# A change to a kernel

A Trainium2 kernel in Tile. Each change is traced through the code before it is run; then its result is given, and at the end why.

## The inputs

From the reference program:

~~~python
D_MODEL = 1024
BATCH = 1
SEQ = 2048
DEPTH = 2
CHUNK = 64
TM_HEAD = 64
TM_WIDTH = D_MODEL // 2
TM_HEADS = TM_WIDTH // TM_HEAD
TM_DECAY_RANK = 64
TM_AICL_RANK = 64
TM_LN_EPS = 64e-5
SC_WIDTH = D_MODEL // 2
SC_KERNEL = 3
CF_WIDTH = D_MODEL // 2
CF_KERNEL = 31
SSD_HEAD = 64
SSD_WIDTH = D_MODEL // 2
SSD_HEADS = SSD_WIDTH // SSD_HEAD
SSD_STATE = 128
SSD_GROUPS = 2
SSD_HPG = SSD_HEADS // SSD_GROUPS
SSD_CONV = 4
SSD_XBC = SSD_WIDTH + 2 * SSD_GROUPS * SSD_STATE
TM_COLS = 4 * TM_WIDTH + TM_DECAY_RANK + TM_AICL_RANK
SC_COLS = 4 * SC_WIDTH
EVEN_COLS = TM_COLS + SC_COLS
CF_COLS = 3 * CF_WIDTH
SSD_COLS = SSD_WIDTH + SSD_XBC + SSD_HEADS
ODD_COLS = CF_COLS + SSD_COLS
NORM_EPS = 1e-6
kernel_name = "hybrid_rwkv7_shortconv_conformer_ssd_trunk"
_first_inputs = setup_inputs
_narrow_inputs = setup_inputs
~~~

The reference program's inputs, by name, type and shape:

~~~text
x: float32 [1, 2048, 1024]
c: float32 [1, 1024]
ada_w: float32 [2, 1024, 3072]
ada_b: float32 [2, 3072]
norm_pre: float32 [2, 1024]
norm_post: float32 [2, 1024]
ev_w_in: float32 [1, 1024, 4224]
ev_w_out: float32 [1, 1024, 1024]
tm_mu: float32 [1, 2176]
tm_w0: float32 [1, 512]
tm_w2: float32 [1, 64, 512]
tm_a0: float32 [1, 512]
tm_a2: float32 [1, 64, 512]
tm_k_k: float32 [1, 8, 64]
tm_k_a: float32 [1, 8, 64]
tm_r_k: float32 [1, 8, 64]
tm_lnx_g: float32 [1, 512]
tm_lnx_b: float32 [1, 512]
sc_conv_w: float32 [1, 3, 512]
od_w_in: float32 [1, 1024, 3080]
od_w_out: float32 [1, 1024, 1024]
cf_conv_w: float32 [1, 31, 512]
cf_conv_b: float32 [1, 512]
cf_ln_g: float32 [1, 512]
cf_ln_b: float32 [1, 512]
ssd_conv_w: float32 [1, 4, 1024]
ssd_conv_b: float32 [1, 1024]
ssd_dt_bias: float32 [1, 8]
ssd_a_log: float32 [1, 8]
ssd_d: float32 [1, 8]
ssd_norm_g: float32 [1, 512]
~~~

## The kernel

This version passes the check below. Parts that the changes do not touch are left out, as marked.

~~~python
from contextlib import ExitStack
import numpy as np
import concourse.bass as bass
import concourse.tile as tile
from concourse import mybir
from concourse._compat import with_exitstack
F32 = mybir.dt.float32
F32R = mybir.dt.float32r
BF16 = mybir.dt.bfloat16
AF = mybir.ActivationFunctionType
ALU = mybir.AluOpType
AX = mybir.AxisListType
PSUM = bass.MemoryType.PSUM
DRAM = bass.MemoryType.DRAM
P = 128
D = 1024
KT = D // P
HALF = 1024
BL = 512
CH = 64
# ... lines 21 to 27 stand in the diff
_OFF = {}
_n = 0
for _name, _w in _COLS:
    _OFF[_name] = (_n, _n + _w)
    _n += _w
NCOL = _n
_CONST = [("ident", 128), ("maskbd", 128), ("onesbd", 128), ("tri", 128), ("parity", 2), ("xinit", 512)]
# ... lines 35 to 40 left out
def host_constants():
    c = np.zeros((P, NCONST + 512), np.float32)
    i = np.arange(P)
    c[:, slice(*_COFF["ident"])] = np.eye(P)
    s, t = i[:, None] % CH, np.arange(CH)[None, :]
    c[:, slice(*_COFF["maskbd"])] = np.concatenate([s < t, s <= t], 1)
    c[:, slice(*_COFF["onesbd"])] = i[:, None] // CH == i[None, :] // CH
    c[:, slice(*_COFF["tri"])] = i[:, None] <= i[None, :]
    dup = (i % 32) // 16
    c[:, slice(*_COFF["parity"])] = dup[:, None] == np.arange(2)[None, :]
    x = np.zeros((P, 16, 32), np.float32)
    for j in range(16):
        x[i, j, 2 * j + dup] = 1.0
    c[:, slice(*_COFF["xinit"])] = x.reshape(P, 512)
    return c
class Job:
    def __init__(self, load, evac, pre=None, mm=None):
        self.load, self.evac, self.pre, self.mm = load, evac, pre, mm
class Trunk:
# ... lines 60 to 89 stand in the diff
    def cst(self, name):
        lo, hi = _COFF[name]
        return self.cc[:, lo:hi]
    def setup(self):
        nc, I = self.nc, self.I
        self.cp = self.const.tile([P, NCOL], F32, name="cp")
        nc.sync.dma_start(out=self.cp, in_=I["cols"])
# ... lines 97 to 103 stand in the diff
            n[0] += w
            return d[:, n[0] - w:n[0]]
        V = nc.vector
        self.omu = take(17)
        V.tensor_scalar(out=self.omu, in0=self.col("mu"), scalar1=-1.0, scalar2=1.0, op0=ALU.mult, op1=ALU.add)
        self.hw0, self.ha0 = take(4), take(4)
        V.tensor_scalar(out=self.hw0, in0=self.col("w0"), scalar1=0.5, scalar2=None, op0=ALU.mult)
        V.tensor_scalar(out=self.ha0, in0=self.col("a0"), scalar1=0.5, scalar2=None, op0=ALU.mult)
        self.hka, self.omhka = take(4), take(4)
        V.tensor_scalar(out=self.hka, in0=self.col("k_a"), scalar1=0.5, scalar2=None, op0=ALU.mult)
        V.tensor_scalar(out=self.omhka, in0=self.col("k_a"), scalar1=-0.5, scalar2=1.0, op0=ALU.mult, op1=ALU.add)
        self.nkk = take(4)
        V.tensor_scalar(out=self.nkk, in0=self.col("k_k"), scalar1=-1.0, scalar2=None, op0=ALU.mult)
        self.lnxg8 = take(4)
        V.tensor_scalar(out=self.lnxg8, in0=self.col("lnx_g"), scalar1=8.0, scalar2=None, op0=ALU.mult)
        self.hsdb = take(8)
        V.tensor_scalar(out=self.hsdb, in0=self.col("sd_b"), scalar1=0.5, scalar2=None, op0=ALU.mult)
        self.hcfg, self.hcflb = take(4), take(4)
        V.tensor_scalar(out=self.hcfg, in0=self.col("cf_g"), scalar1=0.5, scalar2=None, op0=ALU.mult)
        V.tensor_scalar(out=self.hcflb, in0=self.col("cf_lb"), scalar1=0.5, scalar2=None, op0=ALU.mult)
        self.carry = self.const.tile([P, 17 + 8], F32, name="carry")
        V.memset(self.carry, 0.0)
        self.ones = self.const.tile([P, P], F32, name="ones")
# ... lines 127 to 163 stand in the diff
        for hb in range(2):
            ps = self.tr.tile([P, BL], F32, name="tr")
# ... lines 166 to 174 stand in the diff
        self.nc.scalar.copy(out=hi, in_=raw)
        (eng or self.nc.gpsimd).tensor_tensor(out=lo, in0=raw, in1=hi.bitcast(F32), op=ALU.subtract)
    def load_w(self, src, eng=None):
        r = self.raw(src)
        w = []
        for z in range(2):
            t = self.wp.tile([P, 2, BL], F32R, name="w")
            self.split(t[:, 0], t[:, 1], r[:, z * BL:(z + 1) * BL], eng)
            w.append(t)
        return lambda i, k: w[k // 4][:, i, (k % 4) * P:(k % 4 + 1) * P]
    def proj(self, ps, w, a):
        n = 0
        for k in range(KT):
            for i, j in ((0, 0), (0, 1), (1, 0)):
                self.nc.tensor.matmul(ps, lhsT=w(i, k), rhs=a[:, j, k * BL:(k + 1) * BL],
                                      start=(k == 0 and i + j == 0), stop=(k == KT - 1 and i == 1))
# ... lines 191 to 292 stand in the diff
        p = self.st
        self.SC = p.tile([P, 16, 2, P], F32, name="SC")
        self.AR = p.tile([P, 16, P], F32, name="AR")
        self.BKT = p.tile([P, 16, 2, CH], F32, name="BKT")
        self.UV = p.tile([P, 16, 2, CH], F32, name="UV")
        self.scal = p.tile([P, 16, 2], F32, name="scal")
# ... lines 299 to 309 left out
    def mixed(self, ps, ti, tag, bufs=1):
        nc = self.nc
        q = self.t.tile([P, BL + 1], F32, name="q", bufs=2)
        nc.scalar.activation(out=q[:, 1:BL + 1], in_=ps, func=AF.Copy, scale=self.col("mu", ti, ti + 1))
        nc.gpsimd.tensor_copy(q[:, 0:1], self.carry[:, ti:ti + 1])
        nc.gpsimd.tensor_copy(self.carry[:, ti:ti + 1], q[:, BL:BL + 1])
# ... lines 316 to 322 stand in the diff
        def evac_wda(bl, ps):
            self.wda[bl] = self.mixed(ps, 16, "wda", 2)
            A.activation(out=self.wda[bl][0:64], in_=self.wda[bl][0:64], func=AF.Tanh)
        jobs = [Job(W(16), evac_wda)]
# ... lines 327 to 333 stand in the diff
        t = self.t
        mult, add = ALU.mult, ALU.add
        R = (slice(0, 64), slice(64, 128))
        mask = self.cst("maskbd")
        pc = slice(p, p + 1)
        c3 = lambda ap: ap.rearrange("p (c t) -> p c t", t=CH)
        Pt, PI, E, kf, BK, bv, sg = ([None, None] for _ in range(7))
        cs = [slice(0, 8), slice(8, 16)]
        w2 = [None]
        def decay(bl):
            if bl == 0:
                w2[0] = t.tile([P, P], F32, name="w2a2")
                nc.sync.dma_start(out=w2[0], in_=self.I["w2a2"][:, p * P:(p + 1) * P])
            ps = self.tr.tile([P, BL], F32, name="tr")
            TE.matmul(ps, lhsT=w2[0][R[0]], rhs=self.wda[bl][R[0]], start=True, stop=True)
            lw = t.tile([P, BL], F32, name="tA")
            A.activation(out=lw, in_=ps, func=AF.Tanh, scale=0.5, bias=self.hw0[:, pc])
            V.tensor_scalar(out=lw, in0=lw, scalar1=-DECAY, scalar2=-DECAY, op0=mult, op1=add)
            V.tensor_tensor_scan(out=lw, data0=self.reset, data1=lw, initial=0.0, op0=mult, op1=add)
            ps = self.tr.tile([P, BL], F32, name="tr")
            TE.matmul(ps, lhsT=w2[0][R[1]], rhs=self.wda[bl][R[1]], start=True, stop=True)
            th = t.tile([P, BL], F32, name="tD", bufs=2)
            A.activation(out=th, in_=ps, func=AF.Tanh, scale=0.5, bias=self.ha0[:, pc])
            pt = t.tile([P, 8, CH + 1], F32, name="tP", bufs=2)
# ... lines 358 to 360 left out
            A.activation(out=pi, in_=lw, func=AF.Exp, scale=-1.0)
# ... lines 362 to 365 left out
        def evac_k(bl, ps):
            while self.chain_done < (bl + 1) * 8:
                self.tick()
# ... lines 369 to 373 left out
            bk = BK[bl] = t.tile([P, 8, P], F32, name="BK", bufs=2)
# ... lines 375 to 379 left out
            self.bg.append(norm(bl, kap))
        def norm(bl, kap):
            ps = self.tr.tile([P, 4, 2, CH], F32, name="tr")
            for q in range(4):
                TE.transpose(out=ps[:, q].rearrange("p r n -> p (r n)"), in_=kap[:, q * P:(q + 1) * P], identity=self.ident)
            yield
            sq = t.tile([P, 4, 2, CH], F32, name="tA")
            A.activation(out=sq, in_=ps, func=AF.Square)
            ss = self.small.tile([P, 4, 2], F32, name="kss")
            V.tensor_reduce(out=ss, in_=sq, axis=AX.X, op=add)
            V.tensor_scalar(out=ss, in0=ss, scalar1=1e-24, scalar2=None, op0=ALU.max)
            V.reciprocal(out=ss, in_=ss)
            for r in range(2):
                for par in range(2):
                    V.tensor_scalar(out=self.scal[R[1 - r], bl * 8 + par:bl * 8 + 8:2, r], in0=ss[R[par], :, r],
                                    scalar1=-0.5, scalar2=None, op0=mult)
            yield
        def evac_r(bl, ps):
            rm = self.mixed(ps, p, "tG", 2)
            V.tensor_tensor(out=self.AR[:, cs[bl], CH:P], in0=c3(rm), in1=Pt[bl][:, :, 1:CH + 1], op=mult)
            V.scalar_tensor_tensor(out=kf[bl], in0=rm, scalar=self.col("r_k", p, p + 1), in1=kf[bl], op0=mult, op1=mult)
            self.bg.append(scores(bl))
        def scores(bl):
            for c4 in range(2):
                pss = []
                for r in range(2):
                    ps = self.tr.tile([P, 4, P], F32, name="tr")
                    pss.append(ps)
                for c in range(4):
                    for r in range(2):
                        TE.matmul(pss[r][:, c], lhsT=BK[bl][R[r], c4 * 4 + c], rhs=self.AR[R[r], bl * 8 + c4 * 4 + c], start=True, stop=True)
# ... lines 411 to 417 left out
            pss = []
            for r in range(2):
                ps = self.tr.tile([P, 8, CH], F32, name="tr")
# ... lines 421 to 436 left out
            ps = self.tr.tile([P, BL], F32, name="tr")
# ... lines 438 to 441 left out
            ps = self.tr.tile([P, 4, 2, CH], F32, name="tr")
# ... lines 443 to 451 left out
            th = t.tile([P, BL], F32, name="tA")
# ... lines 453 to 457 left out
        for bl in range(2):
# ... lines 459 to 463 left out
    def inverse(self):
        nc = self.nc
        V, A, TE = nc.vector, nc.scalar, nc.tensor
# ... lines 467 to 469 left out
        mult, add = ALU.mult, ALU.add
        TT = t.tile([P, 32, 32], F32, name="BK", bufs=2)
        quad = [(1 - q // 2, q % 2, slice(q * 32, q * 32 + 32)) for q in range(4)]
        for hd, blk, rows in quad:
            src = SC[rows, :, hd, blk * 32:blk * 32 + 32].rearrange("p c t -> p t c").unsqueeze(2).broadcast_to([32, 32, 2, 16])
# ... lines 475 to 489 left out
        XF = t.tile([P, 32, 16, 2], F32, name="BK", bufs=2)
        V.tensor_tensor(out=XF, in0=X.rearrange("p j t -> p t j").unsqueeze(3).broadcast_to([P, 32, 16, 2]),
                        in1=self.cst("parity").unsqueeze(1).unsqueeze(1).broadcast_to([P, 32, 16, 2]), op=mult)
        XT = t.tile([P, 32, 2, 16], F32, name="BK", bufs=2)
        V.transpose(out=XT, in_=XF)
# ... lines 495 to 500 left out
        ps = self.tr.tile([P, 16, 32], F32, name="tr")
# ... lines 502 to 507 left out
        ps = self.tr.tile([P, 16, 32], F32, name="tr")
# ... lines 509 to 514 left out
    def wkv_chunk(self, p, c, yp):
        nc = self.nc
        V, A, G, TE = nc.vector, nc.scalar, nc.gpsimd, nc.tensor
        SC, AR, UV, BKT = self.SC, self.AR, self.UV, self.BKT
# ... lines 519 to 523 left out
        zp = self.ch.tile([P, CH], F32, name="ch")
# ... lines 525 to 530 left out
        up = self.ch.tile([P, CH], F32, name="ch")
# ... lines 532 to 537 left out
        sps = self.ch.tile([P, CH], F32, name="ch")
# ... lines 539 to 541 left out
        V.scalar_tensor_tensor(out=sn, in0=sps, scalar=PL, in1=sp, op0=ALU.mult, op1=ALU.add)
# ... lines 543 to 549 left out
    def wkv_out(self, h, p, bl, yp, bv, sg):
        nc = self.nc
        V, A, G, TE = nc.vector, nc.scalar, nc.gpsimd, nc.tensor
        add, mult = ALU.add, ALU.mult
# ... lines 554 to 556 left out
        m = self.small.tile([P, 8], F32, name="ym")
        V.tensor_reduce(out=m, in_=y, axis=AX.X, op=add)
        V.tensor_scalar(out=m, in0=m, scalar1=1.0 / CH, scalar2=None, op0=mult)
        V.tensor_tensor(out=y, in0=y, in1=m.unsqueeze(2).broadcast_to([P, 8, CH]), op=ALU.subtract)
        yield
        sq = self.t.tile([P, 8, CH], F32, name="tA")
        A.activation(out=sq, in_=y, func=AF.Square)
        v = self.small.tile([P, 8], F32, name="yv")
        V.tensor_reduce(out=v, in_=sq, axis=AX.X, op=add)
# ... lines 566 to 569 left out
        V.tensor_tensor(out=y, in0=y, in1=v.unsqueeze(2).broadcast_to([P, 8, CH]), op=mult)
        yield
        ps = self.tr.tile([P, BL], F32, name="tr")
        for q in range(4):
            TE.transpose(out=ps[:, q * P:(q + 1) * P], in_=y[:, 2 * q:2 * q + 2].rearrange("p a n -> p (a n)"), identity=self.ident)
        yield
        o = self.t.tile([P, BL], F32, name="yo", bufs=2)
        A.activation(out=o, in_=ps, func=AF.Identity, scale=self.lnxg8[:, p:p + 1], bias=self.col("lnx_b", p, p + 1))
        V.tensor_tensor(out=o, in0=o, in1=bv[bl], op=add)
        V.scalar_tensor_tensor(out=o, in0=o, scalar=0.5, in1=sg[bl], op0=mult, op1=mult)
# ... lines 580 to 583 left out
    def shortconv_jobs(self, h, g, W):
        nc = self.nc
        V, A, G = nc.vector, nc.scalar, nc.gpsimd
        add, mult = ALU.add, ALU.mult
        t = self.t
        hs, us = [None, None], [None, None]
        w = self.col("sc_w")
# ... lines 591 to 605 left out
        def evac_g(bl, ps):
            th = t.tile([P, BL], F32, name="tA")
            A.activation(out=th, in_=ps, func=AF.Tanh, scale=0.5)
# ... lines 609 to 612 left out
    def odd_setup(self):
        nc = self.nc
        V = nc.vector
        p = self.st
        mult = ALU.mult
        self.cfw = p.tile([P, 124], F32, name="cfw")
        V.tensor_scalar(out=self.cfw, in0=self.col("cf_w"), scalar1=0.5, scalar2=None, op0=mult)
        self.sdw = p.tile([P, 40], F32, name="sdw")
        V.tensor_scalar(out=self.sdw, in0=self.cp[:, _OFF["sd_w"][0]:_OFF["sd_b"][1]], scalar1=0.5, scalar2=None, op0=mult)
        self.na = p.tile([P, 8], F32, name="na")
        nc.scalar.activation(out=self.na, in_=self.col("a_log"), func=AF.Exp)
        V.tensor_scalar(out=self.na, in0=self.na, scalar1=-1.0, scalar2=None, op0=mult)
        self.ccf = p.tile([P, 4, 30], F32, name="ccf")
        V.memset(self.ccf, 0.0)
        self.csd = p.tile([P, 8, 3], F32, name="csd")
        V.memset(self.csd, 0.0)
# ... lines 629 to 635 stand in the diff
        jobs = [Job(self.load_dt, lambda bl, ps: self.evac_dt(b, st, ps), mm=self.mm_dt)]
        for g in range(2):
            jobs.append(Job(W(20 + g), lambda bl, ps, g=g: self.evac_xbc(4 + g, st, ps)))
        for g in range(2):
            jobs.append(Job(W(22 + g), lambda bl, ps, g=g: self.evac_xbc(6 + g, st, ps)))
        for j in range(4):
            jobs.append(Job(W(16 + j), lambda bl, ps, j=j: self.evac_xbc(j, st, ps)))
        for j in range(4):
            jobs.append(Job(W(12 + j), lambda bl, ps, j=j: self.evac_gate(st["sz"], j, ps, "sz")))
        cf = []
        for j in range(4):
            cf.append(Job(W(4 + j), lambda bl, ps, j=j: self.evac_glu(st, j, ps)))
            cf.append(Job(W(j), lambda bl, ps, j=j: self.evac_val(st, j, ps)))
        cg = [Job(W(8 + j), lambda bl, ps, j=j: self.evac_gate(st["cg"], j, ps, "cg")) for j in range(4)]
        def last(bl, ps, f=jobs[-1].evac):
            f(bl, ps)
            for q in range(4):
                self.bg.append(self.ssd_chunk(b, q, st))
        jobs[-1].evac = last
        def last(bl, ps, f=cg[-1].evac):
            f(bl, ps)
            self.bg.append(self.conf_out(b, st))
        cg[-1].evac = last
        return jobs + cf + cg
    def evac_gate(self, out, j, ps, tag):
        out[j] = th = self.t.tile([P, BL], F32, name=tag, bufs=4)
        self.nc.scalar.activation(out=th, in_=ps, func=AF.Tanh, scale=0.5)
        self.nc.vector.scalar_tensor_tensor(out=th, in0=th, scalar=1.0, in1=ps, op0=ALU.add, op1=ALU.mult)
    def evac_glu(self, st, g, ps):
        st["th"] = self.t.tile([P, BL], F32, name="tA")
        self.nc.scalar.activation(out=st["th"], in_=ps, func=AF.Tanh, scale=0.5)
    def evac_val(self, st, g, ps):
        nc = self.nc
        V, G = nc.vector, nc.gpsimd
        u = self.t.tile([P, BL + 30], F32, name="u", bufs=2)
        G.tensor_copy(u[:, 0:30], self.ccf[:, g])
        V.scalar_tensor_tensor(out=u[:, 30:BL + 30], in0=st["th"], scalar=1.0, in1=ps, op0=ALU.add, op1=ALU.mult)
        G.tensor_copy(self.ccf[:, g], u[:, BL:BL + 30])
        self.bg.append(self.conv31(st, g, u))
    def conv31(self, st, g, u):
        nc = self.nc
        V, A, G = nc.vector, nc.scalar, nc.gpsimd
        add, mult = ALU.add, ALU.mult
        w = lambda j: self.cfw[:, 4 * j + g:4 * j + g + 1]
        acc = st["co"][g] = self.t.tile([P, BL], F32, name="co", bufs=4)
        side = self.t.tile([P, BL], F32, name="cs")
        A.activation(out=acc, in_=u[:, 0:BL], func=AF.Identity, scale=w(0), bias=self.col("cf_b", g, g + 1))
        A.mul(out=side, in_=u[:, 1:BL + 1], mul=w(1))
        pool = list(range(2, 2 + POOL_TAPS))
        dve = list(range(2 + POOL_TAPS, 31))
        while dve:
# ... lines 687 to 689 left out
            if pool:
                j = pool.pop(0)
                pr = self.t.tile([P, BL], F32, name="pr", bufs=2)
                A.mul(out=pr, in_=u[:, j:j + BL], mul=w(j))
                G.tensor_tensor(out=side, in0=pr, in1=side, op=add)
            yield
        assert not pool
        V.tensor_tensor(out=acc, in0=acc, in1=side, op=add)
        yield
    def conf_out(self, b, st):
        nc = self.nc
        V, A, G, TE = nc.vector, nc.scalar, nc.gpsimd, nc.tensor
        add, mult = ALU.add, ALU.mult
# ... lines 703 to 705 left out
        for q in range(4):
            ps = self.tr.tile([P, BL], F32, name="tr")
            for g in range(4):
                TE.transpose(out=ps[:, g * P:(g + 1) * P], in_=co[g][:, q * P:(q + 1) * P], identity=self.ident)
            yield
            sts = self.small.tile([P, 6], F32, name="bst")
# ... lines 712 to 722 left out
            ps = self.tr.tile([P, BL], F32, name="tr")
# ... lines 724 to 726 left out
            w = t.tile([P, BL], F32, name="yo", bufs=2)
# ... lines 728 to 738 left out
        V, A, G = nc.vector, nc.scalar, nc.gpsimd
        add, mult = ALU.add, ALU.mult
# ... lines 741 to 752 left out
        V.scalar_tensor_tensor(out=acc, in0=th, scalar=1.0, in1=acc, op0=add, op1=mult)
# ... lines 754 to 760 left out
        ps = self.tr.tile([P, 4, P], F32, name="tr")
# ... lines 762 to 782 left out
    def evac_dt(self, b, st, ps):
        raw = self.t.tile([16, BL], F32, name="tA")
        self.nc.scalar.copy(out=raw, in_=ps[0:16])
        self.bg.insert(0, self.ssd_dt(b, st, raw))
    def ssd_dt(self, b, st, raw):
        nc = self.nc
        V, A, G, TE = nc.vector, nc.scalar, nc.gpsimd, nc.tensor
        add, mult = ALU.add, ALU.mult
        t = self.t
        ps = self.tr.tile([P, 4, 16], F32, name="tr")
# ... lines 793 to 799 left out
        V.tensor_tensor(out=z, in0=r[:, :, 0:8], in1=r[:, :, 8:16], op=add)
        V.tensor_tensor(out=z, in0=z, in1=self.col("dt_b").unsqueeze(1).broadcast_to([P, 4, 8]), op=add)
        V.scalar_tensor_tensor(out=u, in0=z, scalar=-1.0, in1=z, op0=mult, op1=ALU.max)
        A.activation(out=u, in_=u, func=AF.Exp, scale=-1.0)
        yield
        V.tensor_scalar(out=s, in0=u, scalar1=2.0, scalar2=None, op0=add)
        V.reciprocal(out=s, in_=s)
        V.tensor_tensor(out=u, in0=u, in1=s, op=mult)
        V.tensor_tensor(out=s, in0=u, in1=u, op=mult)
        V.tensor_scalar(out=h, in0=s, scalar1=1.0 / 17, scalar2=None, op0=mult)
# ... lines 810 to 812 left out
        V.scalar_tensor_tensor(out=h, in0=h, scalar=1.0, in1=u, op0=add, op1=mult)
        V.tensor_scalar(out=z, in0=z, scalar1=0.0, scalar2=None, op0=ALU.max)
        V.scalar_tensor_tensor(out=dt, in0=h, scalar=2.0, in1=z, op0=mult, op1=add)
        V.tensor_tensor(out=da, in0=dt, in1=self.na.unsqueeze(1).broadcast_to([P, 4, 8]), op=mult)
        yield
        ps = self.tr.tile([P, 4, 8], F32, name="tr")
        TE.matmul(ps, lhsT=self.cst("tri"), rhs=da, start=True, stop=True)
# ... lines 820 to 822 left out
        ps = self.tr.tile([32, P], F32, name="tr")
        TE.transpose(out=ps, in_=acs.rearrange("p c h -> p (c h)"), identity=self.ident)
        at = t.tile([32, P], F32, name="at")
# ... lines 826 to 832 left out
    def ssd_chunk(self, b, q, st):
        nc = self.nc
        V, A, G, TE = nc.vector, nc.scalar, nc.gpsimd, nc.tensor
        add, mult, sub = ALU.add, ALU.mult, ALU.subtract
        t = self.t
        dt, acs, el, ad, B, C, sz = (st[n] for n in ("dt", "acs", "el", "ad", "B", "C", "sz"))
# ... lines 839 to 843 left out
        nc.sync.dma_start(out=rep, in_=ad[q * 8:(q + 1) * 8].unsqueeze(0).broadcast_to([P, 8, P]))
        ps = self.tr.tile([P, 4, P], F32, name="tr")
        for g in range(2):
            TE.matmul(ps[:, g], lhsT=B[g][:, ts], rhs=C[g][:, ts], start=True, stop=True)
            TE.transpose(out=ps[:, 2 + g], in_=B[g][:, ts], identity=self.ident)
        yield
        cb = t.tile([P, 2, P], F32, name="cb")
        V.tensor_tensor(out=cb, in0=ps[:, 0:2], in1=self.cst("tri").unsqueeze(1).broadcast_to([P, 2, P]), op=mult)
        BT = t.tile([P, 2, P], F32, name="BT")
        A.copy(out=BT, in_=ps[:, 2:4])
        cd = self.small.tile([P, 8], F32, name="cd")
        A.activation(out=cd, in_=rep[:, :, P - 1], func=AF.Exp)
        de = self.small.tile([P, 8], F32, name="de")
        V.tensor_tensor(out=de, in0=rep[:, :, P - 1], in1=acs[:, q], op=sub)
        A.activation(out=de, in_=de, func=AF.Exp)
        xd = t.tile([P, BL], F32, name="xd")
        V.tensor_tensor(out=h3(xd), in0=x, in1=hb(dt[:, q]), op=mult)
        yield
        xw = t.tile([P, BL], F32, name="xw")
        V.tensor_tensor(out=h3(xw), in0=h3(xd), in1=hb(de), op=mult)
# ... lines 864 to 868 left out
        for g in range(2):
            V.tensor_tensor(out=rep[:, 4 * g:4 * g + 4], in0=rep[:, 4 * g:4 * g + 4],
                            in1=cb[:, g:g + 1].broadcast_to([P, 4, P]), op=mult)
        yield
        sps = self.ch.tile([P, BL], F32, name="ch")
        for g in range(2):
            TE.matmul(sps[:, g * 256:(g + 1) * 256], lhsT=BT[:, g], rhs=xw[:, g * 256:(g + 1) * 256], start=True, stop=True)
        yo = self.yps.tile([P, BL], F32, name="yp")
        for g in range(2):
            TE.matmul(yo[:, g * 256:(g + 1) * 256], lhsT=C[g][:, ts], rhs=self.S[:, g * 256:(g + 1) * 256], start=True, stop=True)
# ... lines 879 to 883 left out
        V.tensor_tensor(out=h3(sn), in0=h3(self.S), in1=hb(cd), op=mult)
        V.tensor_tensor(out=sn, in0=sn, in1=sps, op=add)
        self.S = sn
        y = t.tile([P, BL], F32, name="sy")
        V.tensor_tensor(out=h3(y), in0=h3(yo), in1=hb(el[:, q]), op=mult)
        yield
        V.tensor_tensor(out=h3(xw), in0=x, in1=hb(self.col("sd_d")), op=mult)
        V.tensor_tensor(out=y, in0=y, in1=xw, op=add)
        V.tensor_tensor(out=y, in0=y, in1=yd, op=add)
        ps = self.tr.tile([P, BL], F32, name="tr")
        for j in range(4):
            TE.transpose(out=ps[:, j * P:(j + 1) * P], in_=sz[j][:, ts], identity=self.ident)
        yield
        V.tensor_tensor(out=y, in0=y, in1=ps, op=mult)
        sq = t.tile([P, BL], F32, name="th", bufs=2)
        ss = self.small.tile([P, 1], F32, name="ss")
        A.activation(out=sq, in_=y, func=AF.Square, accum_out=ss)
        self.rstd(ss, SSDW, 4e-6)
        yield
        yield
        V.tensor_scalar(out=y, in0=y, scalar1=ss, scalar2=None, op0=mult)
        yield
        ps = self.tr.tile([P, 4, P], F32, name="tr")
        for j in range(4):
            TE.transpose(out=ps[:, j], in_=y[:, j * P:(j + 1) * P], identity=self.ident)
        yield
        o = t.tile([P, 4, P], F32, name="yo", bufs=2)
        V.tensor_tensor(out=o, in0=ps, in1=self.col("sd_ng").unsqueeze(2).broadcast_to([P, 4, P]), op=mult)
        nc.sync.dma_start(out=self.y[1][b][:, 4:8, ts], in_=o)
        yield
SSDW = 512
POOL_TAPS = 9
def tile_trunk(ctx, tc, I, out, T):
# ... lines 917 to 964 stand in the diff
        "sd_b": col(a["ssd_conv_b"]), "sd_ng": col(a["ssd_norm_g"]), "dt_b": rep(a["ssd_dt_bias"]), "a_log": rep(a["ssd_a_log"]),
        "sd_d": rep(a["ssd_d"]),
    }
    f["cols"] = np.concatenate([parts[n] for n, _ in _COLS], 1)
    f["consts"] = host_constants()
    return {n: np.ascontiguousarray(v, dtype=np.float32) if v.dtype == np.float32 else v for n, v in f.items()}
def kernel(**inputs):
    import concourse.bacc as bacc
    from concourse.bass_utils import run_bass_kernel_spmd
    T = inputs["x"].shape[1]
    nc = bacc.Bacc("TRN2", target_bir_lowering=False, num_devices=1)
    arrays, I = {}, {}
    for n, v in lay_out(inputs).items():
        arrays[f"in_{n}_dram"] = v
        I[n] = nc.dram_tensor(f"in_{n}_dram", v.shape, mybir.dt.from_np(v.dtype), kind="ExternalInput").ap()
    out = nc.dram_tensor("out_0_dram", (T, D), F32, kind="ExternalOutput").ap()
    with tile.TileContext(nc) as tc, ExitStack() as ctx:
        tile_trunk(ctx, tc, I, out, T)
    r = run_bass_kernel_spmd(nc, [arrays], core_ids=[0])
    return r.results[0]["out_0_dram"].reshape(1, T, D)
~~~

## The check

Each version is built for the chip and then run in the instruction-level simulator with its race detector on. The run must end, and the outputs must be finite and agree with the reference within bounds. A version can fail by a data race, a semaphore race, a deadlock, NaN or inf, wrong values, a read of memory that it has not written, or a refusal by the build. The simulator fills memory that was never written with NaN and refuses most reads of bytes that still belong to an earlier tile. Tile gives a tile its slot at its first write; tiles of one tag take their slots in the order in which the code first writes them, while other ready work may be reordered; a deadlock over slots is found when the kernel is built.

## Change 1, to the kernel above

~~~diff
--- before.py
+++ after.py
@@ -21,7 +21,7 @@
 TM_TILES = 17
 DECAY = 0.5 * float(np.exp(-0.5))
 _COLS = [
-    ("ada_b", 48), ("norm_pre", 16), ("norm_post", 16), ("mu", 17), ("w0", 4), ("a0", 4), ("k_k", 4),
+    ("c", 8), ("ada_b", 48), ("norm_pre", 16), ("norm_post", 16), ("mu", 17), ("w0", 4), ("a0", 4), ("k_k", 4),
     ("k_a", 4), ("r_k", 4), ("lnx_g", 4), ("lnx_b", 4), ("sc_w", 12), ("cf_w", 124), ("cf_b", 4),
     ("cf_g", 4), ("cf_lb", 4), ("sd_w", 32), ("sd_b", 8), ("sd_ng", 4), ("dt_b", 8), ("a_log", 8), ("sd_d", 8),
 ]
@@ -60,30 +60,45 @@
     def __init__(self, ctx, tc, I, out, T, dbg=None):
         self.ctx, self.tc, self.nc, self.I, self.out, self.T = ctx, tc, tc.nc, I, out, T
         self.NH = T // HALF
-        self.bg = []
+        self.bg, self.urgent, self.slow = [], [], []
+        self.held = False
+        self.h, self.wo = {}, {}
         nc = self.nc
         pool = lambda n, b, **k: ctx.enter_context(tc.tile_pool(name=n, bufs=b, **k))
         self.const = pool("const", 1)
         self.act = pool("act", 2)
         self.wp = pool("wp", 4)
-        self.xp = pool("xp", 4)
+        self.xp = pool("xp", 2)
         self.small = pool("small", 3)
         self.pp = pool("pp", 3, space=PSUM)
         self.tr = pool("tr", 2, space=PSUM)
         self.ch = pool("ch", 1, space=PSUM)
         self.yps = pool("yps", 2, space=PSUM)
         self.dram = pool("dram", 1, space=DRAM)
-    def tick(self, n=1):
-        for _ in range(n):
-            if not self.bg:
-                return
+    def step(self, queue):
+        held = False
+        if queue:
             try:
-                next(self.bg[0])
+                held = next(queue[0])
             except StopIteration:
-                self.bg.pop(0)
-    def drain(self, gen=None):
-        while self.bg and (gen is None or gen in self.bg):
-            self.tick()
+                queue.pop(0)
+        return held
+    def side(self):
+        if self.urgent and not self.held:
+            self.step(self.urgent)
+        else:
+            self.held = self.step(self.slow)
+    def tick(self):
+        self.step(self.bg)
+        self.side()
+    def drain(self, *queues):
+        for queue in queues:
+            while queue:
+                self.step(queue)
+    def ready(self, made, key):
+        while key not in made:
+            self.side()
+        return made[key]
     def col(self, name, a=0, b=None):
         lo, hi = _OFF[name]
         return self.cp[:, lo + a:(hi if b is None else lo + b)]
@@ -97,7 +112,7 @@
         self.cc = self.const.tile([P, NCONST], F32, name="cc")
         nc.scalar.dma_start(out=self.cc, in_=I["consts"][:, :NCONST])
         self.ident = self.cst("ident")
-        d = self.const.tile([P, 80], F32, name="derived")
+        d = self.const.tile([P, 88], F32, name="derived")
         self.derived = d
         n = [0]
         def take(w):
@@ -127,37 +142,42 @@
         V.memset(self.ones, 1.0)
         self.nhalf = self.const.tile([P, 8], F32, name="nhalf")
         V.memset(self.nhalf, -0.5)
-        self.ada, self.gp = {}, {}
+        self.gp = {}
+        self.cact = take(8)
+        nc.scalar.activation(out=self.cact, in_=self.col("c"), func=AF.Tanh, scale=0.5)
+        V.scalar_tensor_tensor(out=self.cact, in0=self.cact, scalar=1.0, in1=self.col("c"), op0=ALU.add, op1=ALU.mult)
+        V.tensor_scalar(out=self.cact, in0=self.cact, scalar1=0.5, scalar2=None, op0=ALU.mult)
+        self.mod = [self.const.tile([P, 24], F32, name=f"mod{l}") for l in range(2)]
+        self.gs = [self.const.tile([P, 16], F32, name=f"gs{l}") for l in range(2)]
         self.yready = [0, 0]
         NBLK = self.T // BL
         self.y = [[self.dram.tile([P, KT, BL], F32, name=f"y{l}_{b}") for b in range(NBLK)] for l in range(2)]
         self.x1 = [self.dram.tile([P, D], F32, name=f"x1_{t}") for t in range(self.T // P)]
-    def modulation(self, l):
-        nc, I = self.nc, self.I
+    def mod_tile(self, l, j, r):
+        nc = self.nc
+        ps = self.ch.tile([P, 1], F32, name="ch")
+        for k in range(KT):
+            nc.tensor.matmul(ps, lhsT=r[:, k * P:(k + 1) * P], rhs=self.cact[:, k:k + 1], start=k == 0, stop=k == KT - 1)
+        m = self.mod[l][:, j:j + 1]
+        nc.vector.tensor_tensor(out=m, in0=ps, in1=self.col("ada_b", 24 * l + j, 24 * l + j + 1), op=ALU.add)
+        if 8 <= j < 16:
+            nc.vector.scalar_tensor_tensor(out=self.gs[l][:, j - 8:j - 7], in0=m, scalar=1.0,
+                                           in1=self.col("norm_pre", 8 * l + j - 8, 8 * l + j - 7), op0=ALU.add, op1=ALU.mult)
+        if j >= 16:
+            nc.vector.tensor_tensor(out=self.gs[l][:, j - 8:j - 7], in0=m, in1=self.col("norm_post", 8 * l + j - 16, 8 * l + j - 15),
+                                    op=ALU.mult)
+    def modulation(self, l, tiles, spread):
+        for j in tiles:
+            r = self.raw(self.I["ada_w"][l, j], "h")
+            for _ in range(spread):
+                yield True
+            self.mod_tile(l, j, r)
+            yield
+    def gate_row(self, l):
+        nc = self.nc
         V = nc.vector
-        crow = self.xp.tile([P, D], F32, name="x")
-        nc.sync.dma_start(out=crow, in_=I["c"][0:1, :].broadcast_to([P, D]))
-        cact = self.xp.tile([P, D], F32, name="x")
-        nc.scalar.activation(out=cact, in_=crow, func=AF.Tanh, scale=0.5)
-        V.scalar_tensor_tensor(out=cact, in0=cact, scalar=1.0, in1=crow, op0=ALU.add, op1=ALU.mult)
-        mod = self.const.tile([P, 24], F32, name=f"mod{l}")
-        for j in range(24):
-            at = self.xp.tile([P, D], F32, name="x") if l or j % 2 else self.t.tile([P, D], F32, name="BK", bufs=2)
-            nc.sync.dma_start(out=at, in_=I["ada_w"][l, j])
-            V.scalar_tensor_tensor(out=at, in0=at, scalar=0.5, in1=cact, op0=ALU.mult, op1=ALU.mult, accum_out=mod[:, j:j + 1])
-            yield
-        V.tensor_tensor(out=mod, in0=mod, in1=self.col("ada_b", 24 * l, 24 * l + 24), op=ALU.add)
-        shift = mod[:, 0:8]
-        gs = self.const.tile([P, 16], F32, name=f"gs{l}")
-        V.scalar_tensor_tensor(out=gs[:, 0:8], in0=mod[:, 8:16], scalar=1.0, in1=self.col("norm_pre", 8 * l, 8 * l + 8),
-                               op0=ALU.add, op1=ALU.mult)
-        V.tensor_tensor(out=gs[:, 8:16], in0=mod[:, 16:24], in1=self.col("norm_post", 8 * l, 8 * l + 8), op=ALU.mult)
-        self.ada[l] = (gs, shift)
-    def gate_row(self, l):
-        nc = self.nc
-        V = nc.vector
-        gs = self.ada[l][0]
-        dg = self.xp.tile([P, 8, P], F32, name="x")
+        gs = self.gs[l]
+        dg = self.xp.tile([P, 8, P], F32, name="h")
         V.tensor_tensor(out=dg, in0=self.ident.unsqueeze(1).broadcast_to([P, 8, P]),
                         in1=gs[:, 8:16].unsqueeze(2).broadcast_to([P, 8, P]), op=ALU.mult)
         gp = self.const.tile([P, D], F32, name="gp")
@@ -166,9 +186,10 @@
             for q in range(4):
                 nc.tensor.matmul(ps[:, q * P:(q + 1) * P], lhsT=self.ones, rhs=dg[:, hb * 4 + q], start=True, stop=True)
             V.tensor_copy(gp[:, hb * BL:(hb + 1) * BL], ps)
-        return gp
-    def raw(self, src):
-        r = self.xp.tile([P, D], F32, name="x")
+            yield True
+        self.gp[l] = gp
+    def raw(self, src, tag="x"):
+        r = self.xp.tile([P, D], F32, name=tag)
         self.nc.sync.dma_start(out=r if len(src.shape) == 2 else r.rearrange("p (k t) -> p k t", k=src.shape[1]), in_=src)
         return r
     def split(self, hi, lo, raw, eng=None):
@@ -191,102 +212,157 @@
                 n += 1
                 if n % 4 == 0:
                     self.tick()
-    def run_jobs(self, jobs, acts):
-        nxt = jobs[0].load()
-        for n, job in enumerate(jobs):
-            w, nxt = nxt, None
-            for bl, a in enumerate(acts):
-                if job.pre:
-                    job.pre(bl)
-                ps = self.pp.tile([P, BL], F32, name="pp")
-                if bl == 0 and n + 1 < len(jobs):
-                    nxt = jobs[n + 1].load()
-                (job.mm or self.proj)(ps, w, a)
-                job.evac(bl, ps)
-    def hblock(self, l, b):
-        nc = self.nc
-        gs, shift = self.ada[l]
+    def run_jobs(self, jobs, acts, freed):
+        N, B = len(jobs), len(acts)
+        if B == 1:
+            order = [(n, 0) for n in range(N)]
+        else:
+            order = [(n, bl) for m in range(2, N - 2) for n, bl in ((m, 0), (m, 1))]
+            pair = lambda n: [(n, 0), (n + 1, 0), (n, 1), (n + 1, 1)]
+            order = pair(0) + order + pair(N - 2)
+        w, todo, uses, left = {}, list(range(N)), [B] * N, [N] * B
+        for n, bl in order:
+            job = jobs[n]
+            if n not in w:
+                w[n] = jobs[todo.pop(0)].load()
+            a = self.ready(self.h, acts[bl])
+            if job.pre:
+                job.pre(bl)
+            ps = self.pp.tile([P, BL], F32, name="pp")
+            if todo and len(w) < 2:
+                nxt = todo.pop(0)
+                w[nxt] = jobs[nxt].load()
+            (job.mm or self.proj)(ps, w[n], a)
+            uses[n] -= 1
+            if not uses[n]:
+                del w[n]
+            left[bl] -= 1
+            if not left[bl]:
+                freed(bl)
+            job.evac(bl, ps)
+    def norm_rows(self, x):
+        nc = self.nc
+        ss = self.small.tile([P, 1], F32, name="ss")
+        ss2 = self.small.tile([P, 2], F32, name="ss2")
+        sq = self.t.tile([P, BL], F32, name="tA")
+        for z in range(2):
+            nc.scalar.activation(out=sq, in_=x[:, z * BL:(z + 1) * BL], func=AF.Square, accum_out=ss2[:, z:z + 1])
+        nc.vector.tensor_tensor(out=ss, in0=ss2[:, 0:1], in1=ss2[:, 1:2], op=ALU.add)
+        self.rstd(ss, D, 1e-6)
+        nc.vector.tensor_scalar(out=x, in0=x, scalar1=ss, scalar2=None, op0=ALU.mult)
+    def to_columns(self, l, a, xs, d0, nd, off):
+        nc = self.nc
+        n = len(xs) * P
+        ps = self.tr.tile([P, BL], F32, name="tr")
+        for dd in range(nd):
+            for q, x in enumerate(xs):
+                nc.tensor.transpose(out=ps[:, dd * n + q * P:dd * n + (q + 1) * P], in_=x[:, (d0 + dd) * P:(d0 + dd + 1) * P],
+                                    identity=self.ident)
+        for dd in range(nd):
+            d = d0 + dd
+            tmp = self.t.tile([P, n], F32, name="yo", bufs=2)
+            nc.scalar.activation(out=tmp, in_=ps[:, dd * n:(dd + 1) * n], func=AF.Identity,
+                                 scale=self.gs[l][:, d:d + 1], bias=self.mod[l][:, d:d + 1])
+            o = slice(d * BL + off, d * BL + off + n)
+            nc.vector.tensor_copy(a[:, 0, o], tmp)
+            nc.vector.tensor_tensor(out=a[:, 1, o], in0=tmp, in1=a.bitcast(F32)[:, 0, o], op=ALU.subtract)
+    def x_rows(self, l, t, x):
+        self.nc.sync.dma_start(out=x, in_=self.I["x"][t * P:(t + 1) * P] if l == 0 else self.x1[t])
+        return x
+    def hblock(self, l, b, spread=1):
+        a = None
+        for half in range(2):
+            xs = [self.x_rows(l, b * 4 + half * 2 + q, self.xp.tile([P, D], F32, name="h")) for q in range(2)]
+            yield True
+            for x in xs:
+                self.norm_rows(x)
+            for _ in range(spread):
+                yield True
+            if a is None:
+                a = self.act.tile([P, 2, KT * BL], F32R, name="act")
+            for g in range(4):
+                self.to_columns(l, a, xs, 2 * g, 2, half * 256)
+                for _ in range(spread):
+                    yield True
+        self.h[l, b] = a
+    def first_block(self):
+        xs = [self.x_rows(0, t, self.t.tile([P, D], F32, name="x0", bufs=4)) for t in range(4)]
+        r = {}
+        for d in range(KT):
+            for j in (8 + d, d):
+                r[j] = self.t.tile([P, D], F32, name="ada", bufs=16)
+                self.nc.sync.dma_start(out=r[j], in_=self.I["ada_w"][0, j])
+        for x in xs:
+            self.norm_rows(x)
         a = self.act.tile([P, 2, KT * BL], F32R, name="act")
-        for half in range(2):
-            xs = []
-            for q in range(2):
-                t = b * 4 + half * 2 + q
-                x = self.xp.tile([P, D], F32, name="x")
-                nc.sync.dma_start(out=x, in_=self.I["x"][t * P:(t + 1) * P] if l == 0 else self.x1[t])
-                ss = self.small.tile([P, 1], F32, name="ss")
-                sq = self.t.tile([P, BL], F32, name="tA")
-                ss2 = self.small.tile([P, 2], F32, name="ss2")
-                for z in range(2):
-                    nc.scalar.activation(out=sq, in_=x[:, z * BL:(z + 1) * BL], func=AF.Square, accum_out=ss2[:, z:z + 1])
-                nc.vector.tensor_tensor(out=ss, in0=ss2[:, 0:1], in1=ss2[:, 1:2], op=ALU.add)
-                self.rstd(ss, D, 1e-6)
-                nc.vector.tensor_scalar(out=x, in0=x, scalar1=ss, scalar2=None, op0=ALU.mult)
-                xs.append(x)
-            for g in range(4):
-                ps = self.tr.tile([P, BL], F32, name="tr")
-                for dd in range(2):
-                    for q in range(2):
-                        nc.tensor.transpose(out=ps[:, dd * 256 + q * P:dd * 256 + (q + 1) * P],
-                                            in_=xs[q][:, (2 * g + dd) * P:(2 * g + dd + 1) * P], identity=self.ident)
-                for dd in range(2):
-                    d = 2 * g + dd
-                    tmp = self.t.tile([P, 256], F32, name="yo", bufs=2)
-                    nc.scalar.activation(out=tmp, in_=ps[:, dd * 256:(dd + 1) * 256], func=AF.Identity,
-                                         scale=gs[:, d:d + 1], bias=shift[:, d:d + 1])
-                    o = d * BL + half * 256
-                    nc.vector.tensor_copy(a[:, 0, o:o + 256], tmp)
-                    nc.vector.tensor_tensor(out=a[:, 1, o:o + 256], in0=tmp, in1=a.bitcast(F32)[:, 0, o:o + 256], op=ALU.subtract)
-        return a
+        for d in range(KT):
+            for j in (8 + d, d):
+                self.mod_tile(0, j, r[j])
+            self.to_columns(0, a, xs, d, 1, 0)
+        self.h[0, 0] = a
     def rstd(self, ss, n, eps):
         nc = self.nc
         nc.gpsimd.tensor_scalar(out=ss, in0=ss, scalar1=1.0 / n, scalar2=eps, op0=ALU.mult, op1=ALU.add)
         nc.gpsimd.tensor_tensor(out=ss, in0=ss, in1=self.nhalf[:, 0:1], op=ALU.pow)
-    def out_proj(self, l, tiles):
-        nc, I = self.nc, self.I
+    def w_out(self, l, dh, spread=0):
+        w = self.act.tile([P, 2, KT * BL], F32R, name="act")
+        for k in range(0, KT, 2):
+            s = slice(k * BL, (k + 2) * BL)
+            r = self.raw(self.I["w_out"][l, dh][:, s], "h")
+            for _ in range(spread):
+                yield True
+            self.split(w[:, 0, s], w[:, 1, s], r, self.nc.vector)
+            self.wo[l, dh] = w
+            for kk in (k, k + 1):
+                self.wo[l, dh, kk] = w
+            yield
+    def out_proj(self, l, order, freed):
+        nc = self.nc
         V = nc.vector
-        if l not in self.gp:
-            self.gp[l] = self.gate_row(l)
-        gp = self.gp[l]
-        ws = []
-        for dh in range(2):
-            w = self.act.tile([P, 2, KT * BL], F32R, name="act")
-            for k in range(0, KT, 2):
-                s = slice(k * BL, (k + 2) * BL)
-                self.split(w[:, 0, s], w[:, 1, s], self.raw(I["w_out"][l, dh][:, s]), V)
-            ws.append(w)
-        tiles = list(tiles)
-        def load(t):
+        gp = self.ready(self.gp, l)
+        tiles = list(range(self.T // P))
+        y, pss, uses = {}, {}, [0, 0]
+        def load():
+            t = tiles.pop(0)
             while self.yready[l] <= t:
                 self.tick()
             b, o = t // 4, (t % 4) * P
-            return self.load_w(self.y[l][b][:, :, o:o + P])
-        nxt = load(tiles[0])
-        for t in tiles:
-            y = nxt
-            x = self.xp.tile([P, D], F32, name="x")
-            nc.sync.dma_start(out=x, in_=I["x"][t * P:(t + 1) * P] if l == 0 else self.x1[t])
-            pss = []
-            ss2 = self.small.tile([P, 2], F32, name="ss2")
-            for dh in range(2):
-                if dh == 1 and t != tiles[-1]:
-                    nxt = load(t + 1)
-                ps = self.pp.tile([P, BL], F32, name="pp")
-                for k in range(KT):
-                    for i, j in ((0, 0), (0, 1), (1, 0)):
-                        nc.tensor.matmul(ps, lhsT=y(i, k), rhs=ws[dh][:, j, k * BL:(k + 1) * BL],
-                                         start=(k == 0 and i + j == 0), stop=(k == KT - 1 and i == 1))
-                    if k % 2:
-                        self.tick()
-                sq = self.t.tile([P, BL], F32, name="tA")
-                nc.scalar.activation(out=sq, in_=ps, func=AF.Square, accum_out=ss2[:, dh:dh + 1])
-                pss.append(ps)
+            y[t] = self.load_w(self.y[l][b][:, :, o:o + P])
+        load()
+        for t, dh in order:
+            if t not in y:
+                load()
+            ps = self.pp.tile([P, BL], F32, name="pp")
+            if tiles and len(y) < 2:
+                load()
+            for k in range(KT):
+                w = self.ready(self.wo, (l, dh, k))
+                for i, j in ((0, 0), (0, 1), (1, 0)):
+                    nc.tensor.matmul(ps, lhsT=y[t](i, k), rhs=w[:, j, k * BL:(k + 1) * BL],
+                                     start=(k == 0 and i + j == 0), stop=(k == KT - 1 and i == 1))
+                if k % 2:
+                    self.tick()
+            uses[dh] += 1
+            if uses[dh] == self.T // P:
+                freed(dh)
+            if dh == 0:
+                ss2 = self.small.tile([P, 2], F32, name="ss2")
+                pss[t] = [ss2]
+            pss[t].append(ps)
+            sq = self.t.tile([P, BL], F32, name="tA")
+            nc.scalar.activation(out=sq, in_=ps, func=AF.Square, accum_out=pss[t][0][:, dh:dh + 1])
+            if dh == 0:
+                continue
+            del y[t]
+            ss2, *ps = pss.pop(t)
+            x = self.x_rows(l, t, self.xp.tile([P, D], F32, name="x"))
             ss = self.small.tile([P, 1], F32, name="ss")
             V.tensor_tensor(out=ss, in0=ss2[:, 0:1], in1=ss2[:, 1:2], op=ALU.add)
             self.rstd(ss, D, 1e-6)
-            for dh in range(2):
+            for z in range(2):
                 o = self.t.tile([P, BL], F32, name="yo", bufs=2)
-                V.scalar_tensor_tensor(out=o, in0=pss[dh], scalar=ss, in1=gp[:, dh * BL:(dh + 1) * BL], op0=ALU.mult, op1=ALU.mult)
-                nc.gpsimd.tensor_tensor(out=x[:, dh * BL:(dh + 1) * BL], in0=x[:, dh * BL:(dh + 1) * BL], in1=o, op=ALU.add)
+                V.scalar_tensor_tensor(out=o, in0=ps[z], scalar=ss, in1=gp[:, z * BL:(z + 1) * BL], op0=ALU.mult, op1=ALU.mult)
+                nc.gpsimd.tensor_tensor(out=x[:, z * BL:(z + 1) * BL], in0=x[:, z * BL:(z + 1) * BL], in1=o, op=ALU.add)
             nc.sync.dma_start(out=self.x1[t] if l == 0 else self.out[t * P:(t + 1) * P], in_=x)
     def even_setup(self):
         nc = self.nc
@@ -316,7 +392,7 @@
         o = self.t.tile([P, BL], F32, name=tag, bufs=bufs)
         nc.vector.scalar_tensor_tensor(out=o, in0=ps, scalar=self.omu[:, ti:ti + 1], in1=q[:, 0:BL], op0=ALU.mult, op1=ALU.add)
         return o
-    def even(self, h, acts):
+    def even(self, h, acts, freed):
         A = self.nc.scalar
         W = lambda ti: (lambda: self.load_w(self.I["w_in0"][ti]))
         self.wda = [None, None]
@@ -327,7 +403,7 @@
         for g in range(4):
             jobs += self.rwkv_jobs(h, g, W)
             jobs += self.shortconv_jobs(h, g, W)
-        self.run_jobs(jobs, acts)
+        self.run_jobs(jobs, acts, freed)
     def rwkv_jobs(self, h, p, W):
         nc = self.nc
         V, A, G, TE = nc.vector, nc.scalar, nc.gpsimd, nc.tensor
@@ -629,7 +705,7 @@
         s = p.tile([P, BL], F32, name="S", bufs=2)
         V.memset(s, 0.0)
         self.S = s
-    def odd(self, b, a):
+    def odd(self, b):
         W = lambda ti: (lambda: self.load_w(self.I["w_in1"][ti]))
         st = {"B": [None] * 2, "C": [None] * 2, "sz": [None] * 4, "co": [None] * 4, "cg": [None] * 4}
         st["xT"] = self.t.tile([P, 4, BL], F32, name="xT")
@@ -917,48 +993,59 @@
     k = Trunk(ctx, tc, I, out, T)
     k.setup()
     NH = T // HALF
+    NB = T // BL
+    with ExitStack() as e:
+        k.t = e.enter_context(tc.tile_pool(name="start", bufs=1))
+        k.first_block()
     with ExitStack() as e:
         k.st = e.enter_context(tc.tile_pool(name="st0", bufs=1))
         k.t = e.enter_context(tc.tile_pool(name="t0", bufs=1))
         k.even_setup()
-        for _ in k.modulation(0):
-            pass
+        k.urgent.append(k.hblock(0, 1))
+        k.slow += [k.modulation(0, range(16, 24), 6), k.gate_row(0), k.modulation(1, range(24), 6)]
         for h in range(NH):
-            acts = [k.hblock(0, 2 * h), k.hblock(0, 2 * h + 1)]
-            k.even(h, acts)
-        k.out_proj(0, range(T // P))
-        for _ in k.modulation(1):
-            pass
-        k.drain()
+            k.even(h, [(0, 2 * h), (0, 2 * h + 1)],
+                   lambda bl: k.urgent.append(k.hblock(0, 2 * h + 2 + bl) if h + 1 < NH else k.w_out(0, bl)))
+        k.drain(k.slow)
+        n = T // P
+        k.out_proj(0, [(t, dh) for t in range(n - 2) for dh in range(2)] + [(t, dh) for dh in range(2) for t in (n - 2, n - 1)],
+                   lambda dh: (k.slow if dh else k.urgent).append(k.hblock(1, dh, 8 * dh or 1)))
+        k.drain(k.urgent, k.bg)
     with ExitStack() as e:
         k.st = e.enter_context(tc.tile_pool(name="st1", bufs=1))
         k.t = e.enter_context(tc.tile_pool(name="t1", bufs=1))
         k.odd_setup()
-        for b in range(T // BL):
-            a = k.hblock(1, b)
-            k.run_jobs(k.odd(b, a), [a])
-        k.out_proj(1, range(T // P))
-        k.drain()
+        k.slow.append(k.gate_row(1))
+        for b in range(NB):
+            def freed(bl):
+                if b + 2 < NB:
+                    k.slow.append(k.hblock(1, b + 2, 8))
+                elif b + 2 == NB:
+                    k.slow.append(k.w_out(1, 0, 8))
+                else:
+                    k.urgent.append(k.w_out(1, 1))
+            k.run_jobs(k.odd(b), [(1, b)], freed)
+        k.out_proj(1, [(t, dh) for t in range(n) for dh in range(2)], lambda dh: None)
+        k.drain(k.bg)
     return k
 def lay_out(inputs):
     a = {n: np.asarray(v) for n, v in inputs.items()}
     f = {}
     f["x"] = np.ascontiguousarray(a["x"][0])
-    f["c"] = a["c"]
-    f["ada_w"] = np.ascontiguousarray(a["ada_w"].transpose(0, 2, 1)).reshape(2, 24, P, D)
-    w = a["ev_w_in"][0]
-    f["w_in0"] = np.ascontiguousarray(w.reshape(KT, P, w.shape[1] // P, P).transpose(2, 1, 0, 3)).reshape(-1, P, D)
+    tiles = lambda w: np.ascontiguousarray(w.reshape(KT, P, w.shape[1] // P, P).transpose(2, 1, 0, 3)).reshape(-1, P, D)
+    f["ada_w"] = np.stack([tiles(w) for w in a["ada_w"]])
+    f["w_in0"] = tiles(a["ev_w_in"][0])
     w = a["od_w_in"][0]
     pad = np.zeros((D, 112), np.float32)
     w = np.concatenate([w, w[:, -8:], pad], 1)
-    f["w_in1"] = np.ascontiguousarray(w.reshape(KT, P, w.shape[1] // P, P).transpose(2, 1, 0, 3)).reshape(-1, P, D)
+    f["w_in1"] = tiles(w)
     w = np.stack([a["ev_w_out"][0], a["od_w_out"][0]])
     f["w_out"] = np.ascontiguousarray(w.reshape(2, KT, P, 2, BL).transpose(0, 3, 2, 1, 4)).reshape(2, 2, P, KT * BL)
     f["w2a2"] = np.concatenate([a["tm_w2"][0], a["tm_a2"][0]], 0)
     col = lambda v: np.ascontiguousarray(np.asarray(v).reshape(-1, P).T)
     rep = lambda v: np.ascontiguousarray(np.broadcast_to(np.asarray(v).reshape(1, -1), (P, np.asarray(v).size)))
     parts = {
-        "ada_b": col(a["ada_b"]), "norm_pre": col(a["norm_pre"]), "norm_post": col(a["norm_post"]), "mu": col(a["tm_mu"]),
+        "c": col(a["c"]), "ada_b": col(a["ada_b"]), "norm_pre": col(a["norm_pre"]), "norm_post": col(a["norm_post"]), "mu": col(a["tm_mu"]),
         "w0": col(a["tm_w0"]), "a0": col(a["tm_a0"]), "k_k": col(a["tm_k_k"]), "k_a": col(a["tm_k_a"]), "r_k": col(a["tm_r_k"]),
         "lnx_g": col(a["tm_lnx_g"]), "lnx_b": col(a["tm_lnx_b"]), "sc_w": col(a["sc_conv_w"]), "cf_w": col(a["cf_conv_w"]),
         "cf_b": col(a["cf_conv_b"]), "cf_g": col(a["cf_ln_g"]), "cf_lb": col(a["cf_ln_b"]), "sd_w": col(a["ssd_conv_w"]),
~~~

### Trace

1. Hunks in order.
- `_COLS` gains `("c", 8)`; the `cols` tensor grows by 32 bytes per partition.
- `Trunk.__init__`: queues `bg`, `urgent`, `slow`, flag `held`, dicts `h`, `wo`; pool `xp` goes from 4 slots of "x" to 2 each of "x" and "h".
- `tick`, `drain` rewritten; `step`, `side`, `ready` new.
- `derived` 80 to 88 columns; `cact`, `mod`, `gs` made in `setup`.
- Modulation becomes PE matmuls into a `[P, 1]` "ch" tile; `gate_row` becomes a generator.
- `run_jobs` builds an order and takes a `freed` callback; `hblock` becomes a generator, `w_out` is a new one; `first_block` is new.
- `out_proj` takes an order; it holds "pp", "ss2" and `y` across iterations.
- `even`, `odd` signatures; `tile_trunk` scheduling with a pool "start"; `lay_out` retiles `ada_w`, adds `c`.

2. Modulation values. The old layout transposed `(0, 2, 1)`, so `ada_w` is [2, 1024, 3072]. `tiles(w)` gives [24, p, k, out], so `r[:, k*P:(k+1)*P]` is lhsT with the input on partitions and 128 outputs as columns. `col(a["c"])` puts c[k*128+p] at [p, k], which matches `rhs=self.cact[:, k:k + 1]`. `cact` is 0.5·(tanh(c/2)+1)·c, the old factor included. The output column is j, bias `24*l + j`. For j=8..15, gs column j-8 uses norm_pre j-8; for j=16..23, gs column j-8 uses norm_post j-16. Both agree with the old slices. Start and stop bracket one column in its own bank; PE writes, VectorE reads one PSUM input.

3. `take` budget: 17+8+8+4+4+8+8 = 57, plus 8 for `cact` = 65 of 88. `cact` is written by the activation before any matmul reads it. `_COLS` and `parts` both carry "c".

4. `first_block`. Tag "x0" has 4 slots for 4 tiles, "ada" 16 for 16. For d=0, tiles 8 and 0 are made, then `to_columns(0, a, xs, 0, 1, 0)` reads gs column 0 and mod column 0, both just written. With four xs, n=512 and nd=1, the transposes fill 0..511 of one bank, and `o` is d*512..d*512+511. At d=7 it ends at 4095. The whole act tile is covered. In `hblock` n=256, nd=2, off 0 or 256: eight d times two halves also cover it.

5. Space. "start" needs 16+64+2+4 = 86 KiB. act is 64, wp 16, xp 16, together 182 KiB. The visible constants (cc, cp, gp, ones and others) add about 9 KiB and small tiles about 2, roughly 193 of 208 KiB. The st/t pools close over the same xp total as before, so they barely grow.

6. Weights in `run_jobs`, B=2. (0,0): load 0, then load 1. (1,0): both present. (0,1): w0 deleted. (1,1): length 1, load 2, delete w1. (2,0): load 3. The middle repeats this. The last pair (N-2,0),(N-1,0),(N-2,1),(N-1,1) holds two. Two weights are 4 "w" tiles, equal to the pool. `todo.pop(0)` equals n whenever a load is forced.

7. Does the new pair order read something unmade? (1,0) comes before (0,1). `decay(0)` reads `self.wda[0]`, set by (0,0). (1,1) follows (0,1), so `wda[1]` exists. Carries keep bl 0 before bl 1 for each tile. The shortconv evacuations are left out in part, but each job still sees its predecessor of the same bl.

8. Can two generators split the two "h" slots? `side` steps urgent only when `held` is false, and slow only when urgent is empty or `held` is true. `modulation` yields True while `r` is live and None after `mod_tile`. Slow `hblock` always yields True until it stops. An urgent `hblock` runs to its end before slow gets a step. `w_out` releases `r` before its bare yield. `drain(k.slow)` leaves `held` stale, but the queue is then empty and the next `side` sets it False. At that point urgent has only `w_out(0, ·)`, with spread 0, holding no "h" tile. Exclusive use stands.

9. Act slots. Order: (0,0), (0,1), (0,2), (0,3), w0, w1, (1,0), (1,1). `freed(bl)` runs after the last matmul on that act is emitted, and the next tile's writes come later. For layer 1: b=0 frees (1,0) for (1,2), b=1 for (1,3), b=2 for w_out 0, b=3 for w_out 1. If w_out 1 overtakes w_out 0, both slots are already free. `h` and `b` are captured late, yet each callback fires inside its own iteration.

10. Can `ready` spin? (0,1) is in urgent; gp[0] is drained; wo keys are filled per k by queued generators; (1,1) sits in slow across the pool change. Is it half-started with tiles of the closed pool? `freed(1)` fires on (15,1), after its last tick, and `drain(k.urgent, k.bg)` does not touch slow, so it starts in t1.

11. `out_proj` end, layer 0: (14,0),(15,0),(14,1),(15,1). "pp" holds 1, 2, 3, then t=14 releases two and (15,1) fits. "ss2" holds two of three; the urgent `norm_rows` uses the third and frees it at once. `y` never exceeds two. `hblock(1,0)` reads x1[0..3] and `hblock(1,1)` x1[4..7], all stored before.

12. Shared single-slot "tA". `evac_glu` leaves `st["th"]` live until `evac_val`, and `norm_rows` now runs beside it. Possible ring: sq waits th, th waits u, u waits an older conv31, that waits co, co waits `conf_out` of the earlier block, whose "tr" tile follows the hblock's. It needs `norm_rows` emitted after th and ahead of that `conf_out`. Slow `hblock` with spread 8 takes 41 steps per half, so `norm_rows` comes near ticks 2 and 43. At 6 ticks a job, `evac_glu` starts with job 13, near tick 78. No th is live then, so the ring does not form.

13. The same question in the even half. At h=1, `hblock(0,3)` overlaps `decay(0)`, whose `lw` holds "tA" until "tP" frees, which waits for chunks of pair 2. The printed chunk tiles are "ch" and "yp", not "tr"; the "tr" users of `inverse` were queued many jobs earlier (four shortconv jobs, 48 ticks). The exact emission of `inverse` is in lines left out. No ring is shown.

14. "ch" with `mod_tile` between chunk yields: its matmul waits for a chunk tile whose reader does not need the modulation. `mod_tile` frees its tile itself, so only delay results. gp has one slot: `gate_row(1)` runs after all layer 0 readers are emitted.

15. `tick(n)` and `drain(gen)` lost their arguments. Every printed caller is `tick()` or passes queues; left-out lines cannot be judged. `odd` no longer gets `a`, and its printed body never uses it.

16. Weighing. No printed line yields wrong values or unwritten reads. The riskiest new access is the "tA" tile of `norm_rows` beside live "tA" tiles, where slot deadlock would be found at build. The call `k.hblock(1, b + 2, 8)` closes it for layer 1, and only partly visible code bears on layer 0. The forecast is that the version passes.

Verdict before the run: it passes the check (chance of passing: 76 in 100).

### Result

The version passed the check.

## Why change 1 passed

A near version deadlocked:

~~~text
DeadlockException: Deadlock detected!
Tile tP_2062 (needed by I-2063, InstMemset from kernel.py::425) is waiting for a slot of tag 'tP' (without tag= or offset=, a tile's tag is its name) of pool 't0' (bufs=2); all of that tag's slots are held by tP_624, tP_806.
Tile w_606 (needed by I-607, InstTensorCopy from kernel.py::188) is waiting for a slot of tag 'w' (without tag= or offset=, a tile's tag is its name) of pool 'wp' (bufs=4); all of that tag's slots are held by w_483, w_486, w_492, w_495.
[cut]
~~~

From that version to this one (the hunks that bear on the fault; 10 others are left out):

~~~diff
--- before.py
+++ after.py
@@ -223,5 +231,6 @@
             ps = self.pp.tile([P, BL], F32, name="pp")
             if todo and len(w) < 2:
-                w[todo[0]] = jobs[todo.pop(0)].load()
+                nxt = todo.pop(0)
+                w[nxt] = jobs[nxt].load()
             (job.mm or self.proj)(ps, w[n], a)
             uses[n] -= 1
~~~

The place most likely to break was the weight prefetch under the new pair order, kept right by `nxt = todo.pop(0)` followed by `w[nxt] = jobs[nxt].load()`. The near version had `w[todo[0]] = jobs[todo.pop(0)].load()`. Python evaluates the right side first, so after job 0 the pop returned 1, and `todo[0]` was then 2: job 1's weights were stored under key 2. At (1,0) key 1 was missing, so `if n not in w` forced a third load. The four "w" slots were held by two loads of two tiles each, `w_483`, `w_486`, `w_492`, `w_495`. Job 0's pair is needed until (0,1), whose matmuls come after those of (1,0) in `order`, and (1,0) waited for `w_606`. The numbering fits: `w_606` comes just before `tP_624`, likely the first decay tile. The wait of `tP_2062` is likely a consequence.

In the passing version keys 0 and 1 exist at (1,0), nothing is loaded until (1,1), and by then `del w[0]` has run. The rule comes from the code (evaluation order, four slots) and the message. The split into tags "x" and "h" with `held` guards against generators that keep shared slots; a deadlock from that alone was not run.

On a chip. No chip run of this version is shown, and a pass in the simulator leaves that open.

The trace in hindsight. Step 6 decided it: it walks the loads (0, then 1 at (0,0), none at (1,0), 2 at (1,1)) and notes that a forced `todo.pop(0)` equals n. Recounted: 65 of 88 derived columns, 182 KiB for "start", act, wp and xp together, 41 steps per half, job 13 near tick 78, 48 ticks for four jobs. Steps 7, 13 and 15 rested partly on left-out lines. The pass settles for this build the "tA" doubts of steps 12 and 13 and the left-out callers of step 15. Step 16 ranked "tA" as riskiest, though the near run broke on the "w" load that step 6 closed.

To carry over. When a prefetch is rekeyed for a new job order, evaluate each assignment in Python's order, then count live weight tiles against the tag's slots at the first out-of-sequence job.
